# A change to a kernel

A Trainium2 kernel in raw Bass. Each change is traced through the code before it is run; then its result is given, and at the end why.

## The inputs

From the reference program:

~~~python
D_MODEL = 1024
BATCH = 1
SEQ = 2048
DEPTH = 1
DEC_BATCH = 1
DEC_SEQ = 256
PAST_LEN = 128
D_MIX = D_MODEL
D_HYENA = D_MIX // 2
HYENA_GROUPS = 8
HYENA_ORDER = 2
SHORT_CONV = 3
FILTER_BANDS = 16
FILTER_EMB = 1 + 2 * FILTER_BANDS
FILTER_HIDDEN = 64
N_DIR = 2
DECAY_MIN = -math.log(1e-2) / 1.5
DECAY_MAX = -math.log(1e-2) / 0.3
DECAY_SHIFT = 0.05
N_HEADS = 8
QK_NOPE = 64
QK_ROPE = 32
QK_HEAD = QK_NOPE + QK_ROPE
V_HEAD = 64
D_ATTN = N_HEADS * V_HEAD
Q_LORA = 256
KV_LORA = 128
ROPE_THETA = 10000.0
Q_BLOCK = 128
N_EXPERTS = 16
EC_CAPACITY = 2
D_EXPERT = 512
EPS = 1e-6
COL_HYENA = (HYENA_ORDER + 1) * D_HYENA
COL_Q = COL_HYENA + Q_LORA
COL_KV = COL_Q + KV_LORA
D_IN = COL_KV + QK_ROPE
kernel_name = "hymba_hyena_mla_ec_encoder"
~~~

The reference program's inputs, by name, type and shape:

~~~text
x_prompt: float32 [1, 2048, 1024]
x_sample: float32 [1, 256, 1024]
attn_norm: float32 [1, 1024]
w_in: float32 [1, 1024, 1952]
conv_w: float32 [1, 3, 1536]
conv_b: float32 [1, 1536]
filt_w1: float32 [1, 33, 64]
filt_b1: float32 [1, 64]
filt_w2: float32 [1, 64, 64]
filt_b2: float32 [1, 64]
filt_w3: float32 [1, 64, 2048]
filt_freq: float32 [1, 64]
filt_decay: float32 [1, 2, 2, 512]
hyena_bias: float32 [1, 2, 512]
q_a_norm: float32 [1, 256]
w_uq: float32 [1, 256, 768]
kv_a_norm: float32 [1, 128]
w_ukv: float32 [1, 128, 1024]
q_norm: float32 [1, 96]
k_norm: float32 [1, 96]
out_norm: float32 [1, 1024]
w_out: float32 [1, 1024, 1024]
mlp_norm: float32 [1, 1024]
w_router: float32 [1, 1024, 16]
w_gate: float32 [1, 16, 1024, 512]
w_up: float32 [1, 16, 1024, 512]
w_down: float32 [1, 16, 512, 1024]
~~~

## The kernel

This version passes the check below. Parts that the changes do not touch are left out, as marked.

~~~python
import math
from contextlib import ExitStack
import numpy as np
import concourse.bass as bass
from concourse import mybir
F32, F16, BF16 = mybir.dt.float32, mybir.dt.float16, mybir.dt.bfloat16
I32, U32 = mybir.dt.int32, mybir.dt.uint32
ALU = mybir.AluOpType
ACT = mybir.ActivationFunctionType
AX = mybir.AxisListType
P = 128
D = 1024
KD = D // P
GROUPS = (2048, 256)
# ... lines 15 to 17 left out
DH = 512
CH = 3 * DH
QL, KVL, RD = 256, 128, 32
CM = QL + KVL + RD
NH, ND, QH, VH = 8, 64, 96, 64
E_N, FE = 16, 512
# ... lines 24 to 27 left out
def dft_tables(L):
    N = 2 * L
    N1, T1 = N // N2, L // N2
    J = P // T1
    q = np.arange(N1)
    k1 = np.where(q == 1, N1 // 2, q // 2)
# ... lines 34 to 38 left out
    first = np.zeros((2, J, T1, J // 2, N1))
    last = np.zeros((2, J // 2, N1, J, T1))
# ... lines 41 to 71 left out
def token_order(L):
    T1 = L // N2
    J = P // T1
# ... lines 75 to 92 left out
    for g, L in enumerate(GROUPS):
# ... lines 94 to 110 left out
    def sem(name):
        TAKEN.append(nc.alloc_semaphore(prefix + name))
        return TAKEN[-1]
# ... lines 114 to 121 left out
def tile_rows(ap, i):
    g = int(i >= NTP)
    J = P // (GROUPS[g] // N2)
    return ap.rearrange("(t i j) c -> i j t c", i=N2 // J, j=J)[i - g * NTP]
def copy_rows(eng, tile, ap, i, sem, store=False):
# ... lines 127 to 135 left out
def project(nc, io):
    W = T // 2
    FCH = [(c, min(c + 512, W)) for c in range(0, W, 512)]
    NCH = CH // P
    BLOCKS = [(0, 512), (512, 512), (1024, 512), (1536, 512), (2048, 256)]
    NB = len(BLOCKS)
    SLOTS = NCH * NB
# ... lines 143 to 145 left out
    F_STEPS = 6 + len(FCH)
    with ExitStack() as ctx:
        def sb(name, shape, dt=F32):
            return ctx.enter_context(nc.sbuf_tensor("pj_" + name, shape, dt))
        sem = semaphores(nc, ctx, "pj_")
# ... lines 151 to 154 left out
        eye = sb("eye", [P, P])
# ... lines 156 to 192 left out
        ps = ctx.enter_context(nc.psum_tensor("pj_ps", [P, 8, 512], F32))
# ... lines 194 to 220 left out
        block = ctx.enter_context(nc.Block())
# ... lines 222 to 279 left out
        def _(pool):
# ... lines 281 to 295 left out
            def root_heads(m):
                for g in range(2):
                    heads = slice(NH * g, NH * g + NH)
# ... lines 299 to 312 left out
        def _(act):
# ... lines 314 to 363 left out
            def move_z(q):
                n, at = divmod(q, NB)
# ... lines 366 to 368 left out
                tiles = slice(4 * at, min(4 * at + 4, NT))
# ... lines 370 to 431 left out
        def _(pe):
# ... lines 433 to 476 left out
            def turn_z(q):
                ch, at = divmod(q, NB)
# ... lines 479 to 536 left out
        def _(dve):
# ... lines 538 to 549 left out
            def angles(n):
# ... lines 551 to 556 left out
                at = F_STEPS * n + len(FCH)
                dve.wait_ge(f_chain, at)
                dve.tensor_scalar(turns, arg, 1 / (2 * math.pi), ROUND, ALU.mult, ALU.add).then_inc(f_chain, 1)
                dve.wait_ge(f_chain, at + 1)
                dve.tensor_scalar(turns, turns, ROUND, None, ALU.subtract).then_inc(f_chain, 1)
            def fold(n):
                at = F_STEPS * n + len(FCH) + 2
                for m, part in enumerate(TWO_PI):
                    dve.wait_ge(f_chain, at + m)
                    dve.scalar_tensor_tensor(arg, turns, -part, arg, ALU.mult, ALU.add).then_inc(f_chain, 1)
                dve.wait_ge(f_chain, at + 3)
                dve.tensor_scalar(arg, arg, PI_BELOW, -PI_BELOW, ALU.min, ALU.max).then_inc(f_chain, 1)
            def scale_weights():
                dve.wait_ge(lt_in, 16 * 7)
                for k in range(2):
                    dve.tensor_scalar(wq[:, k, :], wq[:, k, :], qan[:, k:k + 1], None, ALU.mult).then_inc(scaled, 1)
                dve.tensor_scalar(wkv[:, :], wkv[:, :], kvan[:, 0:1], None, ALU.mult).then_inc(scaled, 1)
            def size_gains():
                dve.tensor_scalar(backs[:, :, :], gain[:, :, :], -1.0, None, ALU.mult).then_inc(sized, 1)
                dve.tensor_reduce(size[:, 0, :], gain[:, :, :], AX.X, ALU.max).then_inc(sized, 1)
                dve.wait_ge(sized, 2)
                dve.tensor_reduce(size[:, 1, :], backs[:, :, :], AX.X, ALU.max).then_inc(sized, 1)
# ... lines 579 to 581 left out
                dve.reciprocal(size[:, 0, :], size_in[:, :]).then_inc(sized, 1)
                dve.wait_ge(sized, 5)
                for g in range(2):
                    dve.tensor_scalar(gain[:, g, :], gain[:, g, :], size[:, 0, g:g + 1], None, ALU.mult).then_inc(scaled, 1)
                dve.scalar_tensor_tensor(size_in[:, 0:1], size_in[:, 0:1], QH ** -0.5, size_in[:, 1:2], ALU.mult, ALU.mult
# ... lines 587 to 609 left out
            def convolve(ch):
                dve.wait_ge(u_moved, NB * ch + 5)
                for g, u in enumerate((uP, uS)):
# ... lines 613 to 616 left out
                    dve.tensor_scalar(out, u[:, 0:n], taps[:, 0, ch:ch + 1], cbias[:, ch:ch + 1], ALU.mult, ALU.add
                                      ).then_inc(conv, 1)
                    for m in (1, 2):
                        dve.wait_ge(conv, 6 * ch + 3 * g + m)
                        dve.scalar_tensor_tensor(out, u[:, m * T1[g]:m * T1[g] + n], taps[:, m, ch:ch + 1], out,
                                                 ALU.mult, ALU.add).then_inc(conv, 1)
            def norm_c(m):
# ... lines 624 to 626 left out
                dve.tensor_scalar(cn[:, m % 2, 0:QL], c[:, m, 0:QL], rc[:, m, 0:1], None, ALU.mult)
                dve.tensor_scalar(cn[:, m % 2, QL:], c[:, m, QL:QL + KVL], rc[:, m, 1:2], None, ALU.mult).then_inc(c_normed, 1)
            def share_rope(m):
                if m == 0:
                    dve.wait_ge(u_done, 1)
                if m >= 2:
                    dve.wait_ge(heads_turned, 4 * m - 4)
                dve.tensor_copy(qk[m % 2][:, NH:, ND:], c[:, m, QL + KVL:].unsqueeze(1).to_broadcast([P, NH, RD])
                                ).then_inc(rope_moved, 1)
            def add_squares(m):
                dve.wait_ge(heads_sq, m + 1)
                if m:
                    dve.wait_ge(with_eps2, 2 * m)
                for g in range(2):
                    heads = slice(NH * g, NH * g + NH)
                    dve.tensor_reduce(ss[:, heads], sq[:, heads, :], AX.X, ALU.add).then_inc(summed, 1)
            def norm_heads(m):
                xh = qk[m % 2]
                turn = xh[:, :, ND:]
                half = RD // 2
                for g in range(2):
                    part = xh[:, NH * g:NH * g + NH, :]
                    dve.wait_ge(have_rh, 2 * m + g + 1)
                    dve.tensor_tensor(part, part, rh[:, NH * g:NH * g + NH].unsqueeze(2).to_broadcast([P, NH, QH]), ALU.mult
                                      ).then_inc(chain, 1)
                    dve.wait_ge(chain, 7 * m + 2 * g + 1)
                    dve.tensor_tensor(part, part, gain[:, g, :].unsqueeze(1).to_broadcast([P, NH, QH]), ALU.mult
                                      ).then_inc(chain, 1)
                dve.wait_ge(chain, 7 * m + 4)
                cos, nsin, sin = (rope[:, m, n0:n1].unsqueeze(1).to_broadcast([P, H2, n1 - n0])
                                  for n0, n1 in ((0, RD), (RD, RD + half), (RD + half, 2 * RD)))
                dve.tensor_tensor(ra, turn, cos, ALU.mult).then_inc(chain, 1)
                dve.tensor_tensor(rb[:, :, 0:half], turn[:, :, half:], nsin, ALU.mult).then_inc(chain, 1)
                dve.tensor_tensor(rb[:, :, half:], turn[:, :, 0:half], sin, ALU.mult).then_inc(chain, 1)
                dve.wait_ge(chain, 7 * m + 7)
                dve.tensor_tensor(turn, ra, rb, ALU.add).then_inc(roped, 1)
            dve.wait_ge(scaled, 5)
            norm_c(0)
            for n in range(SLOTS + 1):
                m = n // 3
                if n % 3 == 0 and 1 <= m < NT + 1:
                    add_squares(m - 1)
                if n and n % NB == 0:
                    convolve(n // NB - 1)
                if n % 3 == 1:
                    if m < NT:
                        share_rope(m)
                    if 1 <= m < NT + 1:
                        norm_heads(m - 1)
# ... lines 676 to 706 stand in the diff
        def ps(name, shape):
            return ctx.enter_context(nc.psum_tensor("at_" + name, shape, F32))
        sem = semaphores(nc, ctx, "at_")
        eye = sb("eye", [P, P])
        q, k, v = sb("q", [QH, L]), sb("k", [QH, L]), sb("v", [P, KT, VH])
        q1 = [sb(f"q1{b}", [QH + 1, L], F16) for b in range(2)]
        k1 = [sb(f"k1{b}", [QH + 1, L], F16) for b in range(2)]
        q2 = [sb(f"q2{b}", [QH, L], F16) for b in range(2)]
        k2 = [sb(f"k2{b}", [QH, L], F16) for b in range(2)]
        vv = [sb(f"vv{b}", [P, KT, VC], BF16) for b in range(2)]
# ... lines 717 to 725 stand in the diff
        rec = sb("rec", [P, 2, TQ])
        osum = sb("osum", [P, 2, TQ, VH])
        o = sb("o", [P, 2, QT, VH])
        pM = [ps(f"pM{r}", [P, 512]) for r in range(2)]
        pS = [ps(f"pS{r}", [P, 512]) for r in range(2)]
        pO = [ps(f"pO{r}", [P, 2, 512]) for r in range(2)]
        consts, ready = sem("consts"), sem("ready")
        qk_in, v_in, split, v_split = sem("qk_in"), sem("v_in"), sem("split"), sem("v_split")
# ... lines 734 to 885 stand in the diff
                last.then_inc(p_free, 1)
            def head(h, b, more):
                for n in range(NS):
                    if n + LAG < NS:
                        scores(h, b, n + LAG)
# ... lines 891 to 976 stand in the diff
    KT = L // P
    NS = NH * KT
    LAG = 2
    VC, VC2 = 1 + 3 * VH, 1 + 2 * VH
    with ExitStack() as ctx:
        def sb(name, shape, dt=F32):
            return ctx.enter_context(nc.sbuf_tensor("as_" + name, shape, dt))
        def ps(name):
            return ctx.enter_context(nc.psum_tensor("as_" + name, [P, 512], F32))
        sem = semaphores(nc, ctx, "as_")
        eye, scale, zero = sb("eye", [P, P]), sb("scale", [P, 1]), sb("zero", [P, 1])
        q, k = sb("q", [QH, NH, L]), sb("k", [QH, NH, L])
        q1, k1 = sb("q1", [QH + 1, NH, L], F16), sb("k1", [QH + 1, NH, L], F16)
        q2, k2 = sb("q2", [QH, NH, L], F16), sb("k2", [QH, NH, L], F16)
        v, vr = sb("v", [P, KT, NH, VH]), sb("vr", [P, KT, NH, VH])
        vv = sb("vv", [P, KT, NH, VC], BF16)
        mx, nmx = sb("mx", [P, NS]), sb("nmx", [NS, P], F16)
        pf = sb("pf", [P, 4, L])
        p1, p2 = ([sb(f"p{m}{n}", [P, L], F16) for n in range(4)] for m in (1, 2))
        rec, osum = sb("rec", [P, 2, KT]), sb("osum", [P, 2, KT, VH])
        o = sb("o", [P, KT, NH, VH])
        pM, pS, pO = [ps(f"pM{n}") for n in range(2)], [ps(f"pS{n}") for n in range(2)], [ps(f"pO{n}") for n in range(4)]
        q_in, k_in, v_in, consts, ready = sem("q_in"), sem("k_in"), sem("v_in"), sem("consts"), sem("ready")
        cast, split, v_split = sem("cast"), sem("split"), sem("v_split")
        slot_made, reduced, turned, moved, max_in = (
            sem("slot_made"), sem("reduced"), sem("turned"), sem("moved"), sem("max_in"))
        s_made, exps, rests, used = sem("s_made"), sem("exps"), [sem("rest_even"), sem("rest_odd")], sem("used")
        inverted, normed, stored = sem("inverted"), sem("normed"), sem("stored")
        block = ctx.enter_context(nc.Block())
        def rest(eng, n):
            eng.wait_ge(exps, n + 1)
            if n >= 4:
                eng.wait_ge(used, n - 3)
            eng.tensor_tensor(p2[n % 4][:, :], pf[:, n % 4, :], p1[n % 4][:, :], ALU.subtract).then_inc(rests[n % 2], 1)
        @block.sync
        def _(sp):
            sp.dma_start(q[:, :, :], io["QK"][0:NH, :, g0:g0 + L].rearrange("h d t -> d h t")).then_inc(q_in, 16)
            sp.dma_start(k[:, :, :], io["QK"][NH:, :, g0:g0 + L].rearrange("h d t -> d h t")).then_inc(k_in, 16)
            sp.dma_start(v[:, :, :, :], io["V"][g0:g0 + L, :, :].rearrange("(k p) h d -> p k h d", p=P)).then_inc(v_in, 16)
            sp.dma_start(eye[:, :], io["tab_eye"]).then_inc(consts, 16)
            sp.dma_start(scale[:, :], io["S"]).then_inc(consts, 16)
            sp.wait_ge(moved, 1)
            sp.dma_start(q1[QH:QH + 1, :, :], nmx[:, :]).then_inc(max_in, 16)
            sp.wait_ge(normed, NH)
            tokens = io["YA"][g0:g0 + L, :].rearrange("(t k j) c -> k j t c", k=KT, j=N2 // KT)
            for kt in range(KT):
                sp.dma_start(tokens[kt], o[:, kt, :, :].rearrange("p h d -> p (h d)")).then_inc(stored, 16)
            sp.wait_ge(stored, 16 * KT)
        @block.gpsimd
        def _(pool):
            pool.memset(zero[:, :], 0.0).then_inc(ready, 1)
            pool.wait_ge(ready, 1)
            pool.memset(k1[QH:QH + 1, :, :], MAX_UNIT).then_inc(ready, 1)
            pool.wait_ge(ready, 2)
            pool.memset(vv[:, :, :, 0:1], 1.0).then_inc(ready, 1)
            pool.wait_ge(ready, 3)
            pool.wait_ge(v_in, 16)
            for kt in range(KT):
                parts = vv[:, kt, :, 1:].rearrange("p h (s d) -> p s h d", s=3)
                nil = zero[:, :].unsqueeze(2).to_broadcast([P, NH, VH])
                for m, (out, a, b, op) in enumerate(((parts[:, 0], v[:, kt], nil, ALU.add),
                                                     (vr[:, kt], v[:, kt], parts[:, 0], ALU.subtract),
                                                     (parts[:, 1], vr[:, kt], nil, ALU.add),
                                                     (parts[:, 2], vr[:, kt], parts[:, 1], ALU.subtract))):
                    if m or kt:
                        pool.wait_ge(v_split, 4 * kt + m)
                    pool.tensor_tensor(out, a, b, op).then_inc(v_split, 1)
            for n in range(1, NS, 2):
                rest(pool, n)
        @block.scalar
        def _(act):
            for x, x1, here in ((q, q1, q_in), (k, k1, k_in)):
                act.wait_ge(here, 16)
                act.activation(x1[0:QH, :, :], x[:, :, :], ACT.Copy).then_inc(cast, 1)
            act.wait_ge(consts, 32)
            for n in range(NS):
                act.wait_ge(s_made, n + 1)
                if n >= 4:
                    act.wait_ge(used, n - 3)
                act.activation(pf[:, n % 4, :], pS[n % 2][:, 0:L], ACT.Exp, scale=scale[:, 0:1])
                act.activation(p1[n % 4][:, :], pS[n % 2][:, 0:L], ACT.Exp, scale=scale[:, 0:1]).then_inc(exps, 1)
        @block.tensor
        def _(pe):
            pe.wait_ge(cast, 2)
            for h in range(NH):
                if h >= 2:
                    pe.wait_ge(reduced, h - 1)
                for t in range(KT):
                    last = pe.matmul(pM[h % 2][:, t * L:(t + 1) * L], q1[0:QH, h, t * P:(t + 1) * P], k1[0:QH, h, :],
                                     start=True, stop=True)
                last.then_inc(slot_made, 1)
            pe.wait_ge(reduced, NH)
            pe.wait_ge(consts, 32)
            pe.transpose(pM[0][0:NS, 0:P], mx[:, :], eye[:, :]).then_inc(turned, 1)
            pe.wait_ge(max_in, 16)
            pe.wait_ge(split, 2)
            pe.wait_ge(ready, 3)
            pe.wait_ge(v_split, 4 * KT)
            def scores(n):
                h, keys = n // KT, slice(n % KT * P, (n % KT + 1) * P)
                if n >= 2:
                    pe.wait_ge(exps, n - 1)
                out = pS[n % 2][:, 0:L]
                pe.matmul(out, k1[:, h, keys], q1[:, h, :], start=True, stop=False)
                pe.matmul(out, k1[0:QH, h, keys], q2[:, h, :], start=False, stop=False)
                pe.matmul(out, k2[:, h, keys], q1[0:QH, h, :], start=False, stop=True).then_inc(s_made, 1)
            def values(n):
                h, kt = n // KT, n % KT
                pe.wait_ge(rests[n % 2], n // 2 + 1)
                if kt == 0 and h >= 4:
                    pe.wait_ge(normed, h - 3)
                for t in range(KT):
                    for part, cols in ((p1, VC), (p2, VC2)):
                        last = pe.matmul(pO[h % 4][:, t * VC:t * VC + cols], part[n % 4][:, t * P:(t + 1) * P],
                                         vv[:, kt, h, 0:cols], start=(kt == 0 and t == 0 and part is p1),
                                         stop=(kt == KT - 1), skip_group_check=True)
# ... lines 1093 to 1100 left out
        def _(dve):
            for h in range(NH):
                dve.wait_ge(slot_made, h + 1)
# ... lines 1104 to 1109 left out
            def normalise(h):
                b = h % 2
                dve.wait_ge(used, KT * h + KT)
                sums = pO[h % 4][:, 0:KT * VC].rearrange("p (t d) -> p t d", d=VC)
# ... lines 1114 to 1129 left out
        def sb(name, shape, dt=F32):
            return ctx.enter_context(nc.sbuf_tensor(f"hy_{name}", shape, dt))
# ... lines 1132 to 1134 left out
             "first": sb("first", [P, 2, 2, P]), "last": sb("last", [P, 2, 2, P]), "ones": sb("ones", [P, P])}
# ... lines 1136 to 1145 left out
def copy_tokens(eng, tile, dram, i, sem, store=False):
    g = group_of(i)
    L = GROUPS[g]
    J = P // (L // N2)
# ... lines 1150 to 1160 left out
def first_stage(nc, io, s, order):
    with ExitStack() as ctx:
        def sb(name, shape):
            return ctx.enter_context(nc.sbuf_tensor(f"fs{order}_{name}", shape, F32))
        sem = semaphores(nc, ctx, f"fs{order}_")
# ... lines 1166 to 1184 left out
        block = ctx.enter_context(nc.Block())
# ... lines 1186 to 1201 left out
        def pairs(eng, step, lag=None):
# ... lines 1203 to 1216 left out
        def _(sp):
# ... lines 1218 to 1222 left out
            for d in range(2):
                at = (2 * d + order) * DH
# ... lines 1225 to 1302 left out
                    pe.matmul(pZ[h][:, :], s["first"][:, group_of(i), h, :], tile_of(s, 0, i), start=True, stop=True
                              ).then_inc(z_made, 1)
# ... lines 1305 to 1312 left out
        def _(dve):
# ... lines 1314 to 1331 left out
            def lag(i, b):
                dve.wait_ge(sized, i + 1)
                dve.wait_ge(summed, i)
                sums = s["norm"][:, group_of(i), :, :]
# ... lines 1336 to 1343 left out
def spectrum_products(nc, io, s, order):
    NB = [L // N2 for L in GROUPS]
    N0 = NB[0] + 1
    STEPS = N0 + NB[1] + 1
    with ExitStack() as ctx:
        def sb(name, shape):
            return ctx.enter_context(nc.sbuf_tensor(f"sp{order}_{name}", shape, F32))
        def ps(name):
            return ctx.enter_context(nc.psum_tensor(f"sp{order}_{name}", [P, DH], F32))
        sem = semaphores(nc, ctx, f"sp{order}_")
# ... lines 1354 to 1366 left out
        block = ctx.enter_context(nc.Block())
# ... lines 1368 to 1373 left out
        def load(eng, n, r):
            g, n = place(n)
            k1 = {0: NB[g], 1: 0}.get(n, n - 1) if isinstance(n, int) else n - 1
            pair = 0 if isinstance(n, int) and n < 2 else n - 1
            eng.dma_start(tab[r][:, :, :], io[f"tab_spec{g}"][k1]).then_inc(step_in[r], 16)
            eng.dma_start(rows_in[r][:, :, :], src[g][pair]).then_inc(step_in[r], 16)
# ... lines 1380 to 1454 left out
def last_stage(nc, io, s, order):
    with ExitStack() as ctx:
        def sb(name, shape):
            return ctx.enter_context(nc.sbuf_tensor(f"ls{order}_{name}", shape, F32))
        sem = semaphores(nc, ctx, f"ls{order}_")
# ... lines 1460 to 1468 left out
        block = ctx.enter_context(nc.Block())
        def load(eng, i, n):
            eng.dma_start(gin[:, n, :, :], io["G"][rows(i, 2 * P), :].rearrange("(h p) c -> p h c", h=2)
                          ).then_inc(g_in[n], 16)
# ... lines 1473 to 1530 left out
def merge(nc, io):
    with ExitStack() as ctx:
        def sb(name, shape, dt=F32):
            return ctx.enter_context(nc.sbuf_tensor("mg_" + name, shape, dt))
        def ps(name, shape):
            return ctx.enter_context(nc.psum_tensor("mg_" + name, shape, F32))
        sem = semaphores(nc, ctx, "mg_")
# ... lines 1538 to 1541 left out
        eye = sb("eye", [P, P])
# ... lines 1543 to 1547 left out
        mx, mxe, rx = sb("mx", [P, 2]), sb("mxe", [P, 2]), sb("rx", [P, 2])
        yn = sb("yn", [P, 2, D])
        yT = [sb(f"yT{b}", [P, KD, P]) for b in range(2)]
        x2 = sb("x2", [P, 2, D])
# ... lines 1552 to 1567 left out
        block = ctx.enter_context(nc.Block())
# ... lines 1569 to 1579 left out
        def load(eng, t, b):
            eng.dma_start(y[:, b, 0:DH], io["YH"][rows(t), :]).then_inc(t_in[b], 16)
            eng.dma_start(y[:, b, DH:], io["YA"][rows(t), :]).then_inc(t_in[b], 16)
            eng.dma_start(x[:, b, :], x_rows(t, ("x_prompt", "x_sample"))).then_inc(t_in[b], 16)
# ... lines 1584 to 1615 left out
        def _(act):
            load(act, 0, 0)
            load(act, 1, 1)
            def square_y(t, b):
# ... lines 1620 to 1623 left out
                for h in range(2):
                    act.activation(junk_y[:, h * DH:(h + 1) * DH], y[:, b, h * DH:(h + 1) * DH], ACT.Square,
                                   scale=DH ** -0.5, accum_out=my[:, b, h:h + 1]).then_inc(squared, 1)
# ... lines 1627 to 1749 left out
        def sb(name, dt=F32):
            return ctx.enter_context(nc.sbuf_tensor("mo_" + name, [P, len(SLOT_TILES), E_N], dt))
        chosen = {"gather": sb("gather", I32), "scatter": sb("scatter", I32), "gate": sb("gate")}
        sem = semaphores(nc, ctx, "mo_")
# ... lines 1754 to 1766 left out
def choose(nc, io, chosen, weights):
    assert CAPS[0] == 2 * P
    NC, NJ = len(SLOT_TILES), NT // 2
    HALF = tuple(n // 2 for n in GROUPS)
    tile_pairs = [(j, j + NTP // 2) for j in range(NTP // 2)] + [(NTP, NTP + 1)]
    assert len(tile_pairs) == NJ
    with ExitStack() as ctx:
        def sb(name, shape, dt=F32):
            return ctx.enter_context(nc.sbuf_tensor("ch_" + name, shape, dt))
        def ps(name, shape):
            return ctx.enter_context(nc.psum_tensor("ch_" + name, shape, F32))
        sem = semaphores(nc, ctx, "ch_")
        eye = sb("eye", [P, P])
# ... lines 1780 to 1785 left out
        cols = sb("cols", [P, 4, NC, 2, E_N])
# ... lines 1787 to 1794 left out
        block = ctx.enter_context(nc.Block())
# ... lines 1796 to 1836 left out
        def _(dve):
# ... lines 1838 to 1849 left out
            for g, order in ((1, 1), (0, 2)):
                dve.wait_ge(aff_ready, order)
                rest = aff[:, sum(HALF[:g]):sum(HALF[:g + 1])]
# ... lines 1853 to 1861 left out
            for m in range(2):
                for g in range(2):
                    s0, n = sum(CAPS[:g]), CAPS[g]
                    ins = dve.tensor_copy(lists[:, 2 + m, s0:s0 + n], lists[:, m, s0:s0 + n][:, ::-1])
# ... lines 1866 to 1879 left out
def experts(nc, io, chosen, weights):
    NC = len(SLOT_TILES)
# ... lines 1882 to 1884 left out
        def sb(name, shape, dt=F32):
            return ctx.enter_context(nc.sbuf_tensor("ex_" + name, shape, dt))
        def ps(name, shape):
            return ctx.enter_context(nc.psum_tensor("ex_" + name, shape, F32))
        sem = semaphores(nc, ctx, "ex_")
        eye = sb("eye", [P, P])
# ... lines 1891 to 1911 left out
        block = ctx.enter_context(nc.Block())
# ... lines 1913 to 2078 left out
def build(nc, io, phases=PHASES):
# ... lines 2080 to 2091 left out
    io = {name: nc.dram_tensor("in_" + name, laid_shape(name), F32, kind="ExternalInput").ap() for name in INPUTS}
    for name, a in tables().items():
        arrays[name] = a
        io[name] = nc.dram_tensor(name, a.shape, F32, kind="ExternalInput").ap()
    for name, shape in SCRATCH.items():
        io[name] = nc.dram_tensor("s_" + name, shape, F32, kind="Internal").ap()
    for name, L in (("y_prompt", GROUPS[0]), ("y_sample", GROUPS[1])):
        io[name] = nc.dram_tensor(name, (1, L, D), F32, kind="ExternalOutput").ap()
# ... lines 2100 to 2102 left out
~~~

## The check

Each version is built for the chip and then run in the instruction-level simulator with its race detector on. The run must end, and the outputs must be finite and agree with the reference within bounds. A version can fail by a data race, a semaphore race, a deadlock, NaN or inf, wrong values, a read of memory that it has not written, or a refusal by the build. The simulator fills memory that was never written with NaN and refuses most reads of bytes that still belong to an earlier tile. The race detector takes semaphore waits and drains, with what follows from them, as order. Queue order serves between TensorE's matmuls and transposes, except in the row-tile case below; on another engine it does not order a compute instruction's write after an earlier compute instruction's read, whatever the distance. It also counts as data races, when nothing orders them, two engines on one PSUM bank and 32-partition quadrant, reads included; two matmuls from different row tiles of one tiling mode into one bank and quadrant; and two Pool instructions in which different Q7 cores both read or both write the same 16 partitions, the cores being counted from each operand's start partition. A wait on an engine's compute instruction covers its earlier compute instructions. Most reads of SBUF or PSUM bytes last written under another tensor's name are refused, padding included.

## Change 1, to the kernel above

~~~diff
--- before.py
+++ after.py
@@ -676,31 +676,30 @@
                 if n % 3 == 2 and m + 1 < NT:
                     norm_c(m + 1)
 MAX_UNIT = 32.0
-TWO = 2
 def attend(nc, io):
     attend_long(nc, io)
     attend_short(nc, io)
 def attend_long(nc, io):
     L = GROUPS[0]
-    QB = min(512, L)
+    QB = 512
     NQ, KT, QT = L // QB, L // P, L // P
     NS = NQ * KT
     LAG = 3
     AHEAD = 2
-    CW = min(512, L)
+    LEAD = KT + 8
+    CW = 512
     NC = L // CW
-    SLOTS = QT * NC
     TQ = QB // P
     VC = 1 + 3 * VH
     VC2 = 1 + 2 * VH
     TURNS = N2 // KT
-    split_at = [1 + j // 2 for j in range(4 * NC)]
-    slot_at = [8 + j * 45 // SLOTS for j in range(SLOTS)]
-    turn_at = 55
-    load_at = 14
+    SPLITS, V_SPLITS = 4 * NC, 8
+    slots_in = [(0, 1)] + [(j,) for j in range(2, KT)] + [()]
+    split_at = [3 + 2 * j for j in range(SPLITS)]
+    v_split_at = [5 + 4 * m for m in range(V_SPLITS)]
     norm_at = 3
-    store_at = 9
-    v_at = [1, 3, 5, 7]
+    own = [n for n in range(NS) if n % 3 == 0]
+    others = [n for n in range(NS) if n % 3]
     with ExitStack() as ctx:
         def sb(name, shape, dt=F32):
             return ctx.enter_context(nc.sbuf_tensor("at_" + name, shape, dt))
@@ -717,9 +716,9 @@
         zero = sb("zero", [P, 1])
         scale = sb("scale", [P, 1])
         vr = sb("vr", [P, KT, VH])
-        mxs = sb("mxs", [P, QT, NC])
-        mx = sb("mx", [P, QT])
-        nmx = sb("nmx", [QT, P], F16)
+        mxs = sb("mxs", [P, TQ, NC])
+        mx = sb("mx", [P, TQ])
+        nmx = sb("nmx", [TQ, P], F16)
         pf = sb("pf", [P, 4, QB])
         p1 = [sb(f"p1{r}", [P, QB], F16) for r in range(4)]
         p2 = [sb(f"p2{r}", [P, QB], F16) for r in range(4)]
@@ -734,152 +733,164 @@
         slot_made, max_ready, max_turned, max_moved, max_in = (
             sem("slot_made"), sem("max_ready"), sem("max_turned"), sem("max_moved"), sem("max_in"))
         p_free, pS_free, o_free, pM_free = sem("p_free"), sem("pS_free"), sem("o_free"), sem("pM_free")
-        s_made, even_done, odd_done = sem("s_made"), sem("even_done"), sem("odd_done")
+        s_made, own_done, others_done = sem("s_made"), sem("own_done"), sem("others_done")
         inverted = sem("inverted")
         o_stored = [sem(f"o_stored{b}") for b in range(2)]
         block = ctx.enter_context(nc.Block())
-        def over_heads(eng, head, peel=False):
-            if peel:
-                head(0, 0, True)
-                head(1, 1, True)
-            with eng.Fori(int(peel), NH // 2 - 1) as i:
+        def first(h):
+            return isinstance(h, int) and h == 0
+        def over_heads(eng, head):
+            head(0, 0, True)
+            head(1, 1, True)
+            with eng.Fori(1, NH // 2 - 1) as i:
                 head(2 * i, 0, True)
                 head(2 * i + 1, 1, True)
             head(NH - 2, 0, True)
             head(NH - 1, 1, False)
-        def load(eng, h):
-            eng.dma_start(q[:, :], io["QK"][h, :, 0:L]).then_inc(qk_in, 16)
-            eng.dma_start(k[:, :], io["QK"][h + NH, :, 0:L]).then_inc(qk_in, 16)
-            eng.dma_start(v[:, :, :], io["V"][0:L, h, :].rearrange("(k p) d -> p k d", p=P)).then_inc(v_in, 16)
-        def rest(eng, h, b, n):
-            r = (b * NS + n) % 4
+        def leading(h, b, n, more):
+            qb, at = divmod(n + LEAD, KT)
+            if qb < NQ:
+                return h, b, qb, at
+            return (h + 1, 1 - b, qb - NQ, at) if more else None
+        def rest(eng, h, n):
+            r = n % 4
             eng.wait_ge(p_free, NS * h + n + 1)
             eng.wait_ge(pS_free, NS * h + n + 3)
             eng.tensor_tensor(p2[r][:, :], pf[:, r, :], p1[r][:, :], ALU.subtract).then_inc(
-                odd_done if n % 2 else even_done, 1)
-        def rest_ahead(eng, h, b, n, more):
+                own_done if n in own else others_done, 1)
+        def rest_ahead(eng, mine, h, n, more):
             if n + AHEAD < NS:
-                rest(eng, h, b, n + AHEAD)
-            elif more:
-                rest(eng, h + 1, 1 - b, n + AHEAD - NS)
+                if n + AHEAD in mine:
+                    rest(eng, h, n + AHEAD)
+            elif more and n + AHEAD - NS in mine:
+                rest(eng, h + 1, n + AHEAD - NS)
         @block.sync
         def _(sp):
+            def load(h):
+                sp.dma_start(k[:, :], io["QK"][h + NH, :, 0:L]).then_inc(qk_in, 16)
+                sp.dma_start(q[:, :], io["QK"][h, :, 0:L]).then_inc(qk_in, 16)
+                sp.dma_start(v[:, :, :], io["V"][0:L, h, :].rearrange("(k p) d -> p k d", p=P)).then_inc(v_in, 16)
+            def load_when_split(h):
+                sp.wait_ge(split, SPLITS * h)
+                sp.wait_ge(v_split, V_SPLITS * h)
+                load(h)
+            def put_max(h, b, qb):
+                sp.wait_ge(max_moved, NQ * h + qb + 1)
+                sp.dma_start(q1[b][QH:QH + 1, qb * QB:(qb + 1) * QB], nmx[:, :]).then_inc(max_in, 16)
+            def store(h, b):
+                sp.wait_ge(o_free, NQ * h + NQ + 2)
+                heads = io["YA"][0:L, bass.ds(h * VH, VH)].rearrange("(t k j) d -> j t k d", k=QT, j=TURNS)
+                for j in range(TURNS):
+                    sp.dma_start(heads[j], o[j * P // TURNS:(j + 1) * P // TURNS, b, :, :]).then_inc(o_stored[b], 16)
+            def head(h, b, more):
+                if not first(h):
+                    store(h - 1, 1 - b)
+                put_max(h, b, 1)
+                put_max(h, b, 2)
+                if more and not (isinstance(h, int) and h == NH - 2):
+                    load_when_split(h + 2)
+                put_max(h, b, 3)
+                if more:
+                    put_max(h + 1, 1 - b, 0)
+            load(0)
             sp.dma_start(eye[:, :], io["tab_eye"]).then_inc(consts, 16)
             sp.dma_start(scale[:, :], io["S"]).then_inc(consts, 16)
-            load(sp, 0)
-            def put_max(h, b):
-                sp.wait_ge(max_moved, h + 1)
-                sp.dma_start(q1[b][QH:QH + 1, :], nmx[:, :]).then_inc(max_in, 16)
-            with sp.Fori(0, NH // 2) as i:
-                put_max(2 * i, 0)
-                put_max(2 * i + 1, 1)
-            sp.wait_ge(max_in, 16 * NH)
+            load_when_split(1)
+            put_max(0, 0, 0)
+            over_heads(sp, head)
+            store(NH - 1, 1)
+            for b in range(2):
+                sp.wait_ge(o_stored[b], 16 * TURNS * NH // 2)
         @block.gpsimd
         def _(pool):
             pool.memset(zero[:, :], 0.0).then_inc(ready, 1)
-            pool.wait_ge(ready, 1)
             for b in range(2):
                 pool.memset(k1[b][QH:QH + 1, :], MAX_UNIT).then_inc(ready, 1)
-                pool.wait_ge(ready, 2 * b + 2)
                 pool.memset(vv[b][:, :, 0:1], 1.0).then_inc(ready, 1)
-                pool.wait_ge(ready, 2 * b + 3)
+            pool.wait_ge(ready, 5)
             def split_v(h, b, m):
-                parts = vv[b][:, :, 1:].rearrange("p k (s d) -> p s k d", s=3)
-                pool.wait_ge(v_split, 4 * h + m) if m else pool.wait_ge(v_in, 16 * h + 16)
-                nil = zero[:, :].unsqueeze(2).to_broadcast([P, KT, VH])
-                if m == 0:
-                    ins = pool.tensor_tensor(parts[:, 0, :, :], v[:, :, :], nil, ALU.add)
-                elif m == 1:
-                    ins = pool.tensor_tensor(vr[:, :, :], v[:, :, :], parts[:, 0, :, :], ALU.subtract)
-                elif m == 2:
-                    ins = pool.tensor_tensor(parts[:, 1, :, :], vr[:, :, :], nil, ALU.add)
+                step, half = divmod(m, 2)
+                tiles = slice(half * KT // 2, (half + 1) * KT // 2)
+                parts = vv[b][:, tiles, 1:].rearrange("p k (s d) -> p s k d", s=3)
+                pool.wait_ge(v_split, V_SPLITS * h + m - 1) if m >= 2 else pool.wait_ge(v_in, 16 * h + 16)
+                nil = zero[:, :].unsqueeze(2).to_broadcast([P, KT // 2, VH])
+                if step == 0:
+                    ins = pool.tensor_tensor(parts[:, 0, :, :], v[:, tiles, :], nil, ALU.add)
+                elif step == 1:
+                    ins = pool.tensor_tensor(vr[:, tiles, :], v[:, tiles, :], parts[:, 0, :, :], ALU.subtract)
+                elif step == 2:
+                    ins = pool.tensor_tensor(parts[:, 1, :, :], vr[:, tiles, :], nil, ALU.add)
                 else:
-                    ins = pool.tensor_tensor(parts[:, 2, :, :], vr[:, :, :], parts[:, 1, :, :], ALU.subtract)
+                    ins = pool.tensor_tensor(parts[:, 2, :, :], vr[:, tiles, :], parts[:, 1, :, :], ALU.subtract)
                 ins.then_inc(v_split, 1)
-            def store(h, b):
-                pool.wait_ge(o_free, NQ * h + NQ + 2)
-                heads = io["YA"][0:L, bass.ds(h * VH, VH)].rearrange("(t k j) d -> j t k d", k=QT, j=TURNS)
-                for j in range(TURNS):
-                    pool.dma_start(heads[j], o[j * P // TURNS:(j + 1) * P // TURNS, b, :, :]).then_inc(o_stored[b], 16)
             def head(h, b, more):
                 for n in range(NS):
-                    if n % 2:
-                        rest_ahead(pool, h, b, n, more)
-                    if more:
-                        for m in range(4):
-                            if v_at[m] == n:
-                                if m == 0:
-                                    pool.wait_ge(p_free, NS * h + 4)
-                                split_v(h + 1, 1 - b, m)
-                    if n == store_at and not (isinstance(h, int) and h == 0):
-                        store(h - 1, 1 - b)
-            for m in range(4):
+                    rest_ahead(pool, others, h, n, more)
+                    if more and n in v_split_at:
+                        if n == v_split_at[0]:
+                            pool.wait_ge(p_free, NS * h + 4)
+                        split_v(h + 1, 1 - b, v_split_at.index(n))
+            for m in range(V_SPLITS):
                 split_v(0, 0, m)
-            rest(pool, 0, 0, 1)
-            over_heads(pool, head, peel=True)
-            store(NH - 1, 1)
-            for b in range(2):
-                pool.wait_ge(o_stored[b], 16 * TURNS * NH // 2)
+            rest(pool, 0, 1)
+            over_heads(pool, head)
         @block.scalar
         def _(act):
             act.sem_inc(pS_free, 2)
             act.wait_ge(consts, 32)
-            act.wait_ge(split, 4 * NC)
-            act.wait_ge(v_split, 4)
-            load(act, 1)
             def head(h, b, more):
                 for n in range(NS):
-                    r = b * NS + n
                     act.wait_ge(s_made, NS * h + n + 1)
                     act.wait_ge(p_free, NS * h + n + 1)
-                    act.activation(pf[:, r % 4, :], pS[r % 2][:, 0:QB], ACT.Exp, scale=scale[:, 0:1])
-                    act.activation(p1[r % 4][:, :], pS[r % 2][:, 0:QB], ACT.Exp, scale=scale[:, 0:1]).then_inc(pS_free, 1)
-                    if n == load_at and more and not (isinstance(h, int) and h == NH - 2):
-                        act.wait_ge(split, 4 * NC * h + 8 * NC)
-                        act.wait_ge(v_split, 4 * h + 8)
-                        load(act, h + 2)
+                    act.activation(pf[:, n % 4, :], pS[n % 2][:, 0:QB], ACT.Exp, scale=scale[:, 0:1])
+                    act.activation(p1[n % 4][:, :], pS[n % 2][:, 0:QB], ACT.Exp, scale=scale[:, 0:1]).then_inc(pS_free, 1)
             over_heads(act, head)
         @block.tensor
         def _(pe):
             pe.sem_inc(p_free, 4)
             pe.wait_ge(consts, 32)
             pe.wait_ge(ready, 5)
-            def slot(h, b, j):
+            def slot(h, b, qb, j):
                 if j == 0:
-                    pe.wait_ge(split, 4 * NC * h + 2 * NC)
-                    if not (isinstance(h, int) and h == 0):
-                        pe.wait_ge(max_moved, h)
-                pe.wait_ge(pM_free, TWO * SLOTS * h + TWO * (j + 1))
-                at = (j % NC) * CW
-                pe.matmul(pM[j % 2][:, 0:CW], q1[b][0:QH, (j // NC) * P:(j // NC + 1) * P], k1[b][0:QH, at:at + CW],
-                          start=True, stop=True).then_inc(slot_made, TWO)
-            def turn_max(h):
-                pe.wait_ge(max_ready, h + 1)
-                pe.transpose(pM[0][0:QT, 0:P], mx[:, :], eye[:, :]).then_inc(max_turned, 1)
+                    pe.wait_ge(split, SPLITS * h + NC + qb + 1)
+                    if not (first(h) and qb == 0):
+                        pe.wait_ge(max_moved, NQ * h + qb)
+                pe.wait_ge(pM_free, NS * h + KT * qb + j + 1)
+                tile, at = qb * TQ + j // NC, (j % NC) * CW
+                pe.matmul(pM[j % 2][:, :], q1[b][0:QH, tile * P:(tile + 1) * P], k1[b][0:QH, at:at + CW],
+                          start=True, stop=True).then_inc(slot_made, 1)
+            def lead(h, b, qb, at):
+                for j in slots_in[at]:
+                    slot(h, b, qb, j)
+                if at == KT - 1:
+                    pe.wait_ge(max_ready, NQ * h + qb + 1)
+                    pe.transpose(pM[0][0:TQ, 0:P], mx[:, :], eye[:, :]).then_inc(max_turned, 1)
             def scores(h, b, n):
-                r = b * NS + n
                 qb, kt = n // KT, n % KT
                 if n == 0:
-                    pe.wait_ge(split, 4 * NC * h + 4 * NC)
-                    pe.wait_ge(max_in, 16 * h + 16)
+                    pe.wait_ge(split, SPLITS * h + SPLITS)
+                if kt == 0:
+                    pe.wait_ge(max_in, 16 * NQ * h + 16 * qb + 16)
                 pe.wait_ge(pS_free, NS * h + n + 1)
                 keys, queries = slice(kt * P, (kt + 1) * P), slice(qb * QB, (qb + 1) * QB)
-                pe.matmul(pS[r % 2][:, 0:QB], k1[b][:, keys], q1[b][:, queries], start=True, stop=False)
-                pe.matmul(pS[r % 2][:, 0:QB], k1[b][0:QH, keys], q2[b][:, queries], start=False, stop=False)
-                pe.matmul(pS[r % 2][:, 0:QB], k2[b][:, keys], q1[b][0:QH, queries], start=False, stop=True
-                          ).then_inc(s_made, 1)
+                out = pS[n % 2][:, :]
+                pe.matmul(out, k1[b][:, keys], q1[b][:, queries], start=True, stop=False)
+                pe.matmul(out, k1[b][0:QH, keys], q2[b][:, queries], start=False, stop=False)
+                pe.matmul(out, k2[b][:, keys], q1[b][0:QH, queries], start=False, stop=True).then_inc(s_made, 1)
             def values(h, b, n):
-                r = (b * NS + n) % 4
+                r = n % 4
                 qb, kt = n // KT, n % KT
-                o_at = (b * NQ + qb) % 2
-                pe.wait_ge(odd_done if n % 2 else even_done, NS // 2 * h + n // 2 + 1)
+                if n in own:
+                    pe.wait_ge(own_done, len(own) * h + own.index(n) + 1)
+                else:
+                    pe.wait_ge(others_done, len(others) * h + others.index(n) + 1)
                 if n == 0:
-                    pe.wait_ge(v_split, 4 * h + 4)
+                    pe.wait_ge(v_split, V_SPLITS * h + V_SPLITS)
                 if kt == 0:
                     pe.wait_ge(o_free, NQ * h + qb + 1)
                 for t in range(TQ):
                     for part, cols in ((p1, VC), (p2, VC2)):
-                        last = pe.matmul(pO[o_at][:, t // 2, (t % 2) * VC:(t % 2) * VC + cols],
+                        last = pe.matmul(pO[qb % 2][:, t // 2, (t % 2) * VC:(t % 2) * VC + cols],
                                          part[r][:, t * P:(t + 1) * P], vv[b][:, kt, 0:cols],
                                          start=(kt == 0 and t % 2 == 0 and part is p1), stop=(kt == KT - 1),
                                          skip_group_check=True)
@@ -891,86 +902,84 @@
                     elif more:
                         scores(h + 1, 1 - b, n + LAG - NS)
                     values(h, b, n)
-                    if more:
-                        for j in range(SLOTS):
-                            if slot_at[j] == n:
-                                slot(h + 1, 1 - b, j)
-                        if n == turn_at:
-                            turn_max(h + 1)
-            for j in range(SLOTS):
-                slot(0, 0, j)
-            turn_max(0)
+                    ahead = leading(h, b, n, more)
+                    if ahead:
+                        lead(*ahead)
+            for n in range(-LEAD, 0):
+                lead(*leading(0, 0, n, True))
             for n in range(LAG):
                 scores(0, 0, n)
             over_heads(pe, head)
         @block.vector
         def _(dve):
-            dve.sem_inc(pM_free, 2 * TWO)
+            dve.sem_inc(pM_free, 2)
             dve.sem_inc(o_free, 2)
             def split_qk(h, b, j):
-                first, (x, x1, x2) = j < 2 * NC, ((q, q1[b], q2[b]), (k, k1[b], k2[b]))[j % 2]
-                c = slice((j // 2 % NC) * CW, (j // 2 % NC + 1) * CW)
+                x, x1, x2 = ((k, k1[b], k2[b]), (q, q1[b], q2[b]))[j // NC % 2]
+                c = slice(j % NC * CW, (j % NC + 1) * CW)
                 if j == 0:
                     dve.wait_ge(qk_in, 32 * h + 32)
-                if first:
+                if j < 2 * NC:
                     dve.tensor_copy(x1[0:QH, c], x[:, c]).then_inc(split, 1)
                 else:
-                    dve.wait_ge(split, 4 * NC * h + j - 2 * NC + 1)
+                    dve.wait_ge(split, SPLITS * h + j - 2 * NC + 1)
                     dve.tensor_tensor(x2[:, c], x[:, c], x1[0:QH, c], ALU.subtract).then_inc(split, 1)
-            def slot(h, j):
-                dve.wait_ge(slot_made, TWO * SLOTS * h + TWO * (j + 1))
-                dve.tensor_reduce(mxs[:, j // NC, j % NC:j % NC + 1], pM[j % 2][:, 0:CW], AX.X, ALU.max
-                                  ).then_inc(pM_free, TWO)
-            def join(h):
-                dve.wait_ge(pM_free, TWO * SLOTS * h + TWO * (SLOTS + 2))
-                if not (isinstance(h, int) and h == 0):
-                    dve.wait_ge(max_turned, h)
+            def slot(h, qb, j):
+                J = NS * h + KT * qb + j
+                dve.wait_ge(slot_made, J + 1)
+                if j == 0 and not (first(h) and qb == 0):
+                    dve.wait_ge(max_ready, NQ * h + qb)
+                dve.tensor_reduce(mxs[:, j // NC, j % NC:j % NC + 1], pM[j % 2][:, :], AX.X, ALU.max).then_inc(pM_free, 1)
+            def join(h, qb):
+                block = NQ * h + qb
+                dve.wait_ge(pM_free, NS * h + KT * qb + KT + 2)
+                if not (first(h) and qb == 0):
+                    dve.wait_ge(max_turned, block)
                 dve.tensor_reduce(mx[:, :], mxs[:, :, :], AX.X, ALU.max).then_inc(max_ready, 1)
-                dve.wait_ge(max_turned, h + 1)
-                if not (isinstance(h, int) and h == 0):
-                    dve.wait_ge(max_in, 16 * h)
-                dve.tensor_scalar(nmx[:, :], pM[0][0:QT, 0:P], -1.0 / MAX_UNIT, None, ALU.mult).then_inc(max_moved, 1)
+                dve.wait_ge(max_turned, block + 1)
+                if not (first(h) and qb == 0):
+                    dve.wait_ge(max_in, 16 * block)
+                dve.tensor_scalar(nmx[:, :], pM[0][0:TQ, 0:P], -1.0 / MAX_UNIT, None, ALU.mult).then_inc(max_moved, 1)
+            def lead(h, b, qb, at):
+                for j in slots_in[at]:
+                    slot(h, qb, j)
+                if at == KT - 1:
+                    join(h, qb)
             def normalise(h, b, qb):
-                o_at = (b * NQ + qb) % 2
+                o_at = qb % 2
                 dve.wait_ge(p_free, NS * h + KT * (qb + 1) + 4)
                 if qb == 0 and not early(h):
                     dve.wait_ge(o_stored[b], 8 * TURNS * h - 8 * TURNS * b)
-                tiles = max(1, TQ // 2)
-                sums = pO[o_at][:, 0:tiles, 0:(TQ // tiles) * VC].rearrange("p a (t d) -> p a t d", d=VC)
-                shape = lambda x: x.rearrange("p (a t) d -> p a t d", a=tiles)
-                dve.reciprocal(rec[:, o_at, :].rearrange("p (a t) -> p a t", a=tiles), sums[:, :, :, 0]).then_inc(inverted, 1)
-                for a in range(tiles):
-                    dve.tensor_reduce(osum[:, o_at, a * (TQ // tiles):(a + 1) * (TQ // tiles), :],
+                sums = pO[o_at][:, :, 0:2 * VC].rearrange("p a (t d) -> p a t d", d=VC)
+                dve.reciprocal(rec[:, o_at, :].rearrange("p (a t) -> p a t", a=2), sums[:, :, :, 0]).then_inc(inverted, 1)
+                for a in range(2):
+                    dve.tensor_reduce(osum[:, o_at, a * 2:(a + 1) * 2, :],
                                       sums[:, a, :, 1:].rearrange("p t (s d) -> p t d s", s=3), AX.X, ALU.add
                                       ).then_inc(inverted, 1)
-                dve.wait_ge(inverted, (tiles + 1) * (NQ * h + qb + 1))
+                dve.wait_ge(inverted, 3 * (NQ * h + qb + 1))
                 dve.tensor_tensor(o[:, b, qb * TQ:(qb + 1) * TQ, :], osum[:, o_at, :, :],
                                   rec[:, o_at, :].unsqueeze(2).to_broadcast([P, TQ, VH]), ALU.mult).then_inc(o_free, 1)
             def head(h, b, more):
                 for n in range(NS):
-                    if n % 2 == 0:
-                        rest_ahead(dve, h, b, n, more)
+                    rest_ahead(dve, own, h, n, more)
+                    ahead = leading(h, b, n, more)
+                    if ahead:
+                        lead(*ahead)
                     if n % KT == norm_at:
                         if n >= KT:
                             normalise(h, b, n // KT - 1)
-                        elif not (isinstance(h, int) and h == 0):
+                        elif not first(h):
                             normalise(h - 1, 1 - b, NQ - 1)
-                    if more:
-                        for j in range(4 * NC):
-                            if split_at[j] == n:
-                                split_qk(h + 1, 1 - b, j)
-                        for j in range(SLOTS):
-                            if slot_at[j] == n:
-                                slot(h + 1, j)
-                        if n == turn_at:
-                            join(h + 1)
-            for j in range(4 * NC):
+                    if more and n in split_at:
+                        split_qk(h + 1, 1 - b, split_at.index(n))
+            for j in range(NC + 1):
                 split_qk(0, 0, j)
-            for j in range(SLOTS):
-                slot(0, j)
-            join(0)
-            rest(dve, 0, 0, 0)
-            over_heads(dve, head, peel=True)
+            for n in range(-LEAD, 0):
+                lead(*leading(0, 0, n, True))
+                if n + LEAD + NC + 1 < SPLITS:
+                    split_qk(0, 0, n + LEAD + NC + 1)
+            rest(dve, 0, 0)
+            over_heads(dve, head)
             normalise(NH - 1, 1, NQ - 1)
 def attend_short(nc, io):
     L, g0 = GROUPS[1], GROUPS[0]
~~~

### Trace

1. The hunks, in order.
- Constants: `TWO` goes; `LEAD` = 24, `SPLITS` = 16, `V_SPLITS` = 8, `slots_in`, `split_at` = 3, 5, …, 33, `v_split_at` = 5, 9, …, 33; `own` has 22 steps, `others` 42. NQ = 4, KT = 16, NS = 64, NC = 4, TQ = 4.
- Shapes: `mxs` [128,4,4], `mx` [128,4], `nmx` [4,128]; all shrink.
- Semaphores `own_done`, `others_done`; `rest` now uses n % 4.
- SP: takes loads, stores and per-block `put_max`; `qk_in`, `v_in`, `max_in`, `o_stored`.
- Pool: the waits between memsets become one `wait_ge(ready, 5)`; `split_v` in halves.
- ACT: loads removed.
- PE: per-block `slot`, `lead`, transpose into `pM[0][0:TQ]`; new waits in `scores`, `values`.
- DVE: new split order, `slot`, `join`, `lead`, interleaved prologue.

2. Pool memsets. Removed: `wait_ge(ready, 1)`, `wait_ge(ready, 2b+2)`, `wait_ge(ready, 2b+3)`. Five memsets now issue back to back:
- M1 `zero[:, :]`, partitions 0–127.
- M2 `k1[0][96:97, :]`, partition 96.
- M3 `vv[0][:, :, 0:1]`, partitions 0–127.
- M4 `k1[1][96:97, :]`; M5 `vv[1][:, :, 0:1]`.
The bytes are disjoint, so there is no plain overlap. Do different Q7 cores write the same 16 partitions? Cores count from each operand's start partition. M1 starts at 0, so partitions 96–111 fall to core 6. M2 starts at 96, so its partition falls to core 0. Both write in group 96–111, from different cores. No wait stands between M1 and M2; the only one, `pool.wait_ge(ready, 5)`, follows M5. The Trainium skill, GPSIMD Engine Reference, warns that consecutive Pool instructions are no barrier between cores. The check counts exactly this pairing as a data race. It repeats for M2/M3, M3/M4 and M4/M5. These are the first Pool instructions of the block and the pair is unordered on every schedule.

3. `split_v`. m = 0, 1 wait `v_in` ≥ 16h+16; m = 2 waits `v_split` ≥ 8h+1, which is m = 0, the writer of `parts[:, 0]` half 0; m = 7 waits 8h+6, which is m = 5. `vr` rewritten at m = 2 of head h+1 waits for m = 0 of that head, and a wait on Pool covers its earlier reads of `vr`. `vv[1-b]` overwrite: `p_free` ≥ 64h+4 means all values of head h−1 are done. All operands start at partition 0. Closed by these waits.

4. Loads. `load_when_split(h)` waits `split` ≥ 16h and `v_split` ≥ 8h, so all reads of `q`, `k`, `v` for head h−1 are complete. `qk_in` ≥ 32h+32 is the full count, since load h+1 cannot issue before DVE has passed that wait and made its splits.

5. Splits. j 0–3 write `k1` chunks, 4–7 `q1`, 8–11 `k2`, 12–15 `q2`. j = 8 waits 16h+1 (j = 0); j = 12 waits 16h+5 (j = 4). PE slot for block qb waits 16h+4+qb+1: all of `k1` and `q1` chunk qb. Overwrite of `k1[1-b]` at n = 3 of head h: DVE ran `rest(h, 3)` at n = 1, waiting `p_free` ≥ 64h+4, which covers head h−1 on PE. For h = 0, buffer 1 is fresh.

6. Lead schedule. Prologue n = −24…−1 gives block 0 entire and block 1 at 0–7. In a head, n = 0–7 finishes block 1, 8–23 is block 2, 24–39 block 3, 40–55 next head's block 0, 56–63 its block 1 start. `slots_in` has 16 entries covering j 0–15, with at = 15 empty. Slot J = 64h+16qb+j waits `pM_free` ≥ J+1; with the seed 2 that is reduce J−2 done, same bank. Head h+1's first slot at n = 40 needs `split` ≥ 16(h+1)+5, made at n = 11.

7. `pM[0]` and the transpose. It waits `max_ready` ≥ block+1; `join` first waited `pM_free` ≥ 64h+16qb+18, all sixteen reduces. DVE reads it after `max_turned` ≥ block+1. The next block's j = 0 waits `max_moved` ≥ block number, so it overwrites only after that read. `mxs` rewrite waits `max_ready`; `mx` rewrite waits `max_turned`; `nmx` rewrite waits `max_in` ≥ 16·block. fp32 [4,128] transpose into PSUM is legal.

8. `max_in`. `put_max` B waits `max_moved` ≥ B+1, which follows DVE's wait on 16B, so DMA B issues after B−1 landed. Can PE's wait 16B+16 be met by DMA B+1? DMA B+1 needs join B+1's wait on 16(B+1), so it comes later. PE's wait for (0, 1) is at scores(16), issued at n = 13; DMA for block 2 follows the transpose at n = 23. `q1[1-b]` row 96 for (h+1, 0) is written after PE's transpose at n = 55, after head h−1's reads.

9. Deadlock, PE against DVE. At n, DVE does `rest(n+2)` needing `p_free` ≥ n+3 (values n−2) and `pS_free` ≥ n+5 (exp n+2, scores issued at PE step n−1), then reduces slots made at PE step n. PE at step n needs reduce J−2, from DVE step n−2 or n−1 (at = 1: j = 2 needs j = 0 at step n−1). The transpose at step n needs DVE step n's join, whose inputs come from earlier PE steps. `normalise` at n % 16 = 3 needs the values of step n−4. Prologue: PE slot j = 0 of block 1 needs `split` ≥ 6, made at DVE's first prologue trip. Every wait points backwards.

10. Deadlock, SP. `store(h−1)` waits `o_free` ≥ 4h+2, the normalise at DVE n = 3 of head h. `put_max(h, 1)` follows the join at n = 7; that join waits `max_in` for (h, 0), issued earlier on SP. `put_max(h, 2)` follows n = 23. `load_when_split(h+2)` needs DVE and Pool to reach n = 33; they need scores up to 36, and scores(32) needs `max_in` for block 2, already issued. `put_max(h, 3)` follows n = 39; scores(48) is issued at n = 45. The order holds. With `Fori(1, 3)` heads 2–5 load 4–7; head 6 skips its load.

11. `own` / `others`. Index arithmetic 22h+i+1 and 42h+i+1 matches emission: prologue does step 0 on DVE and step 1 on Pool; n = 62, 63 emit next head's 0 (own) and 1 (others). NS % 4 = 0 and NQ % 2 = 0, so the simplified slot indices equal the old ones.

12. Stores. TURNS depends on `N2`, and `early` is defined in lines left out. Final wait: four stores per buffer × 16·TURNS, which equals `16 * TURNS * NH // 2`. `o[:, b]` rewrite waits `o_stored[b]` ≥ 8·TURNS·(h−b): for h = 2, one store; for h = 7, three.

13. Weighing. The rescheduled pipeline closes on its waits, the tightest being the `pM[0]` reuse held by `pe.wait_ge(max_moved, NQ * h + qb)`. The one open fault is step 2: full-partition and partition-96 memsets on Pool, unordered, with core 6 and core 0 writing the same 16-partition group. It occurs at the start of `attend_long` on every schedule, so the run is expected to fail there as a data race.

Verdict before the run: it fails with a data race (chance of passing: 10 in 100).

### Result

The version failed with a data race.

~~~text
RaceCondition: Serialization hazard (Pool instruction with Q7 core 6 writing SBUF partitions 96-111 then Pool instruction with Q7 core 0 writing SBUF partitions 96-111): the earlier instruction is Pool instruction #120 and engine Pool is only synchronized with Pool instructions through #119 when the current instruction issues; two Q7 cores both reading, or both writing, the same 16 SBUF partitions at the same time can corrupt data and hang the Pool engine (seen on trn2 hardware). Make the Pool engine wait for the earlier instruction's completion before it issues the current one.
Earlier instruction:
I-4463 :  PL Memset out=[dt.float32@at_zero_set:[[1, 128], [1, 1]]] mode=Const constant=0  update:S[at_ready]++1
Current instruction:
I-4464 :  PL Memset out=[dt.float16@at_k10_set+196608:[[2048, 1], [1, 2048]]] mode=Const constant=20480  update:S[at_ready]++1
~~~

## Trying a fix

Step 2 of the trace found it: Pool #120 (`zero`) has core 6 on partitions 96-111 and the `k1[0]` memset core 0, both unordered. A repair must separate memsets from partition 0 from those at 96; grouping them by start needs one wait between.

~~~diff
--- before.py
+++ after.py
@@ -806,6 +806,8 @@
             pool.memset(zero[:, :], 0.0).then_inc(ready, 1)
             for b in range(2):
+                pool.memset(vv[b][:, :, 0:1], 1.0).then_inc(ready, 1)
+            pool.wait_ge(ready, 3)
+            for b in range(2):
                 pool.memset(k1[b][QH:QH + 1, :], MAX_UNIT).then_inc(ready, 1)
-                pool.memset(vv[b][:, :, 0:1], 1.0).then_inc(ready, 1)
             pool.wait_ge(ready, 5)
             def split_v(h, b, m):
~~~

The three memsets from partition 0 give each core the same partitions, and both `k1` memsets use core 0 on partition 96. The wait for 3 separates the groups, and the wait for 5 separates the second from `split_v`, whose operands start at 0. Five increments remain, so the PE wait still fits. The new risk is small; what remains is a fault in the rescheduled pipeline or in left-out lines that the early stop hid. Chance of passing: 87 in 100.

The patched version passed the check.

The run confirms that the regrouped memsets with one added wait clear the message, and the rest of the rescheduled pipeline passed in the same run; the patched version was not run on a chip. The patch cures the fault. It gives up only the overlap between the three memsets from partition 0 and the two `k1` rows; within each group no wait is added, so merging most of the waits survives.

## Why change 1 failed

The rule comes from the check: two Pool instructions in which different Q7 cores both read or both write the same 16 partitions need a wait or an explicit drain between them, the cores being counted from each operand's start partition. That the bytes are disjoint does not help.

Before the change, `pool.wait_ge(ready, 1)` and the waits on `2 * b + 2` and `2 * b + 3` protected these lines.

**On a chip.** The message reports corruption and a Pool hang seen on trn2, so a chip is at risk.

The trace in hindsight. Step 2 decided it. The later pairs that it listed were not reported, since the run stopped at the first. One sentence is inexact: step 9 says that PE at step n needs reduce J−2 "from DVE step n−2 or n−1", but at = 0 the slot j = 0 of a later block needs the previous block's j = 14, reduced at step n−3. That is still backwards, so the step's conclusion stands, and the patched version passed. Step 12 rested on left-out `N2` and `early`.

To carry over. When a change removes or merges the waits between Pool compute instructions, compare the start partitions and extents of their outputs, and likewise of their inputs: a full-height tile next to a slice starting at partition 96 puts two Q7 cores on one 16-partition group, even with disjoint bytes.
